# A change to a kernel

A Trainium2 kernel in raw Bass. Each change is traced through the code before it is run; then its result is given, and at the end why.

## The inputs

From the reference program:

~~~python
D_MODEL = 1024
BATCH = 1
SEQ = 256
DEPTH = 1
N_BRANCH = 4
BRANCH_W = D_MODEL // 4
POOL_WINDOWS = (2, 4, 8, 16)
POOL_GROUPS = len(POOL_WINDOWS)
POOL_GW = BRANCH_W // POOL_GROUPS
SG_HEADS = 4
SG_CHUNK = 128
SG_HD = BRANCH_W // SG_HEADS
CONV_WIDTH = 31
ATT_HEADS = 4
ATT_HD = BRANCH_W // ATT_HEADS
ATT_BLOCK = 128
COL_SIZES = (
    BRANCH_W,
    2 * BRANCH_W,
    2 * BRANCH_W,
    BRANCH_W,
    BRANCH_W,
    BRANCH_W,
    ATT_HEADS,
    N_BRANCH * D_MODEL,
)
COL_TOTAL = int(sum(COL_SIZES))
COL_SPLITS = tuple(int(i) for i in np.cumsum(COL_SIZES)[:-1])
N_EXPERTS = 64
TOP_K = 6
N_GROUPS = 8
TOPK_GROUPS = 4
EXPERT_FF = 256
SHARED_FF = 256
ROUTE_SCALE = 2.5
MOE_CHUNK = 128
EPS = 1e-6
N_MOD = 6
kernel_name = "hybrid_pool_sgmlp_conformer_fox_moe_adaln"
_drawn_inputs = setup_inputs
def setup_inputs(seed: int = 0) -> dict:
    key = jax.random.key(seed)
    ks = jax.random.split(key, 32)
    f32 = jnp.float32
    n = lambda i, shape: jax.random.normal(ks[i], shape, dtype=f32)
    L, D, E = DEPTH, D_MODEL, N_EXPERTS
    return {
        "x": n(0, (BATCH, SEQ, D)),
        "c": n(1, (BATCH, D)),
        "w_in": n(2, (L, D, COL_TOTAL)) * D ** -0.5,
        "b_f": 3.0 + 0.5 * n(3, (L, ATT_HEADS)),
        "pool_w": n(4, (L, POOL_GROUPS, POOL_GW, POOL_GW)) * POOL_GW ** -0.5,
        "pool_scale": 1.0 + 0.1 * n(5, (L, BRANCH_W)),
        "sg_ln_g": 1.0 + 0.1 * n(6, (L, BRANCH_W)),
        "sg_ln_b": 0.02 * n(7, (L, BRANCH_W)),
        "sg_w": n(8, (L, SG_HEADS, SG_CHUNK, SG_CHUNK)) * (0.5 * SG_CHUNK ** -0.5),
        "sg_b": 1.0 + 0.1 * n(9, (L, SG_HEADS, SG_CHUNK)),
        "conv_w": n(10, (L, CONV_WIDTH, BRANCH_W)) * CONV_WIDTH ** -0.5,
        "conv_b": 0.02 * n(11, (L, BRANCH_W)),
        "conv_ln_g": 1.0 + 0.1 * n(12, (L, BRANCH_W)),
        "conv_ln_b": 0.02 * n(13, (L, BRANCH_W)),
        "w_branch": n(14, (L, N_BRANCH, BRANCH_W, D)) * BRANCH_W ** -0.5,
        "w_out": n(15, (L, D, D)) * D ** -0.5,
        "mix_norm_g": 1.0 + 0.1 * n(16, (L, D)),
        "ffn_norm_g": 1.0 + 0.1 * n(17, (L, D)),
        "ada_w": n(18, (L, D, N_MOD * D)) * (0.5 * D ** -0.5),
        "ada_b": 0.02 * n(19, (L, N_MOD * D)),
        "router_w": n(20, (L, D, E)) * D ** -0.5,
        "router_bias": 0.01 * n(21, (L, E)),
        "exp_w1": n(22, (L, E, D, EXPERT_FF)) * D ** -0.5,
        "exp_w3": n(23, (L, E, D, EXPERT_FF)) * D ** -0.5,
        "exp_w2": n(24, (L, E, EXPERT_FF, D)) * EXPERT_FF ** -0.5,
        "shared_w1": n(25, (L, D, SHARED_FF)) * D ** -0.5,
        "shared_w3": n(26, (L, D, SHARED_FF)) * D ** -0.5,
        "shared_w2": n(27, (L, SHARED_FF, D)) * SHARED_FF ** -0.5,
        "final_norm_g": 1.0 + 0.1 * n(28, (D,)),
    }
def setup_inputs(seed=0):
    import zlib
    import numpy as np
    out = dict(_drawn_inputs(seed))
    spreads = {}
    factors = {'sg_ln_g': 3.095, 'sg_ln_b': 26.535, 'conv_b': 3.527, 'conv_ln_b': 3.761}
    for name, (base, spread) in spreads.items():
        noise = np.random.default_rng([zlib.crc32(name.encode()), seed]).standard_normal(out[name].shape)
        drawn = base * np.exp(spread * noise) if base else spread * noise
        out[name] = __import__('jax').numpy.asarray(drawn.astype(out[name].dtype))
    for name, factor in factors.items():
        out[name] = (out[name] * factor).astype(out[name].dtype)
    return out
~~~

## The kernel

This version passes the check below. Parts that the changes do not touch are left out, as marked.

~~~python
from contextlib import ExitStack
import concourse.bass as bass
from concourse import mybir
F32 = mybir.dt.float32
I32 = mybir.dt.int32
F32R = mybir.dt.float32r
ALU = mybir.AluOpType
ACT = mybir.ActivationFunctionType
AX = mybir.AxisListType.X
P = 128
D = 1024
T = 256
TB = T // P
KD = D // P
# ... lines 15 to 25 left out
CAP = 32
PAIRS = E // 2
MAX_PASS = P // CAP
# ... lines 29 to 32 left out
RING_PAIRS = 2
SLOTS = 6 * RING_PAIRS
STEPS = PAIRS // RING_PAIRS
GROUP = 4
BODY_PAIRS = 2 * GROUP
BODIES = PAIRS // BODY_PAIRS
BODY_STEPS = BODY_PAIRS // RING_PAIRS
SPLIT = BODIES // 2
SPARE_PAIR = BODY_PAIRS - 1
SPAN = GROUP * P
UNIT = 2048
LOW, HIGH = slice(0, UNIT // 2), slice(UNIT // 2, UNIT)
MIX = ["conv_g", "conv_a", "q", "k", "v", "sg_v", "sg_u", "pool"]
FIRST_READS = 6
# ... lines 47 to 68 left out
C_AT, C_W = {}, 0
# ... lines 70 to 75 left out
P_AT, P_W = {}, 0
# ... lines 77 to 85 left out
def decoder_layer(nc, a, out):
    with ExitStack() as ctx:
# ... lines 88 to 91 left out
        def carver(region, size):
            at = [0]
# ... lines 94 to 190 left out
        y_part = [sb(f"y_part{i}", [P, D], F32R) for i in range(2)]
        take = sb("take", [P, 2, GROUP, TB, 2 * CAP], F32R)
        give = sb("give", [P, 2, P], F32R)
        gate_parts = sb("gate_parts", [P, TB, 2, E], F32R)
        turner = sb("turner", [P, 2, P + 8], F32R)
        turned = const[:, C_AT["inv"]:C_AT["inv"] + 4 * P].rearrange("p (r j s) -> p r j s", r=2, j=2)
        h_part = [sb(f"h_part{i}", [P, TB, KD, P], F32R) for i in range(2)]
        hid_s = router[:, :, :].rearrange("p k e -> p (k e)").rearrange("p (t f) -> p t f", t=TB)
        sc_T = turned[:, 0, :, :]
        y_last = [h_part[i][:, 0, :, :].rearrange("p k q -> p (k q)") for i in range(2)]
        def gathered_at(parity, m, k):
            return xg[:, k // 2, k % 2 * GROUP + m, :] if parity else xg[:, m, k % 2 * GROUP + k // 2, :]
        def gathered_row(parity, k):
            return xg[:, k // 2, k % 2 * GROUP:(k % 2 + 1) * GROUP, :] if parity else xg[:, :, k % 2 * GROUP + k // 2, :]
# ... lines 205 to 221 left out
        bank = [ctx.enter_context(nc.psum_tensor(f"bank{i}", [P, 512], F32)) for i in range(8)]
        B_UNIT = [0, 1]
        B_UNIT_0 = [0, 4]
# ... lines 225 to 232 stand in the diff
        w13_landed = [sem(f"w13_landed{r}") for r in range(RING_PAIRS)]
        w13_low = [sem(f"w13_low{r}") for r in range(RING_PAIRS)]
        w13_half = sem("w13_half")
        w2_last = sem("w2_last")
        spare_landed = sem("spare_landed")
        w2_landed = [sem(f"w2_landed{r}") for r in range(RING_PAIRS)]
        w13_used = [sem(f"w13_used{r}") for r in range(RING_PAIRS)]
        w2_used = [sem(f"w2_used{r}") for r in range(RING_PAIRS)]
        names = """x_in const_in par_in misc_in late_in bias_in v_step a_step p_step
# ... lines 242 to 250 left out
            take_built pair_gates gate_mm slot_gated gathered gath_read first_read sig1_done th_done hid_done turn_done turn_read
            sw2_gated x2_top give_read y0_done y_gated y_top y_low y_high pos_next sum_done x3_sq x3_var x3_rstd last_scaled last_done fin_done stored""".split()
        S = {n: sem(n) for n in names}
        unit_read = [sem(f"unit_read{b}") for b in range(2)]
        def cn(name, lo=0, hi=None):
            at = C_AT[name]
            return const[:, at + lo:at + (CONST[name] if hi is None else hi)]
        def pr(name, lo=0, hi=None):
            at = P_AT[name]
            return par[:, at + lo:at + (PARAM[name] if hi is None else hi)]
# ... lines 261 to 298 left out
        def _(sp):
            sp.dma_start(x_sb[:, :, :], a["x"][0].rearrange("(b p) d -> p b d", p=P)).then_inc(S["x_in"], 16)
            for u in UNITS:
                if u in BEFORE:
                    sp.wait_ge(*used_up(BEFORE[u]))
# ... lines 304 to 307 left out
                sp.dma_start(dst, src).then_inc(landed[SLOT[u]], 16)
            def load_13(r, e, w, it, cols=slice(0, UNIT)):
                sp.dma_start(ring[:, 6 * r + 2 * e + w, cols],
                             w13_src[w][bass.ds(it * (2 * RING_PAIRS) + (2 * r + e), 1), :, cols].rearrange("e p n -> (e p) n"))\
                  .then_inc(w13_low[r] if cols == LOW else w13_landed[r], 16)
            def load_2(r, e, it):
                sp.dma_start(ring[:, 6 * r + 4 + e, :],
                             w2_src[bass.ds(it * (2 * RING_PAIRS) + (2 * r + e), 1)].rearrange("e p n -> (e p) n"))\
                  .then_inc(w2_landed[r], 16)
            def load_pair(r, use, it, halves, first_e=0):
                if isinstance(use, int) and halves and use == 1:
                    sp.wait_ge(w13_half, 1)
                else:
                    sp.wait_ge(w13_used[r], use)
                for cols in ((LOW, HIGH) if halves else (slice(0, UNIT),)):
                    if isinstance(use, int) and use == 1 and cols == HIGH:
                        load_spare_half(1)
                        sp.wait_ge(w13_used[r], use)
                    for e in range(first_e, 2):
                        for w in range(first_e if cols == HIGH else 0, 2):
                            load_13(r, e, w, it, cols)
                sp.wait_ge(w2_used[r], use)
                for e in range(first_e, 2):
                    load_2(r, e, it)
            def load_body(body, of):
                for j in range(BODY_STEPS):
                    for r in range(RING_PAIRS):
                        load_pair(r, body * BODY_STEPS + j, of * BODY_STEPS + j, 2 * j + r >= BODY_PAIRS - 2)
            def load_spare_half(j):
                sp.wait_ge(*[(S["picked_done"], TB), (S["pair_gates"], 1)][j])
                sp.dma_start(spare_half[j], w2_src[2 * SPARE_PAIR][:, j * D:(j + 1) * D]).then_inc(spare_landed, 16)
            for r in range(RING_PAIRS):
                for e in range(2):
                    for w in range(2):
                        sp.wait_ge(*used_up(LAST[6 * r + 2 * e + w]))
                        load_13(r, e, w, 0)
                if r:
                    sp.wait_ge(S["acc_done"], N_GATE)
                    sp.wait_ge(S["x2_done"], 4)
                    sp.wait_ge(S["x2_sq"], 4)
                    for w in range(2):
                        sp.dma_start(spare[:, w, :], w13_src[w][2 * SPARE_PAIR]).then_inc(spare_landed, 16)
                    sp.wait_ge(S["h2_done"], TB)
                    sp.dma_start(scale_f, w13_src[0][2 * SPARE_PAIR + 1][:, HIGH]).then_inc(spare_landed, 16)
                    load_spare_half(0)
                for e in range(2):
                    sp.wait_ge(*used_up(LAST[6 * r + 4 + e]))
                    load_2(r, e, 0)
            for step in range(1, BODY_STEPS):
                for r in range(RING_PAIRS):
                    n = 2 * step + r
                    load_pair(r, step, step, n in (2, SPARE_PAIR - 1, SPARE_PAIR), 1 if n == SPARE_PAIR else 0)
            sp.wait_ge(S["npass_done"], 1)
            more = sp.value_load(n_more[0:1, 0:1], min_val=0, max_val=MAX_PASS - 1)
# ... lines 362 to 381 stand in the diff
                                 w2_src[E - 2 + e].rearrange("p (j d) -> p j d", j=2)[:, :, hf * 512:(hf + 1) * 512])\
                      .then_inc(w2_last if hf else w2_landed[1], 16)
            sp.wait_ge(w13_used[0], more * STEPS + STEPS)
            sp.dma_start(final_g, a["final_norm_g"].rearrange("(o d) -> o d", o=1).partition_broadcast(P)).then_inc(S["final_in"], 16)
            for k in range(4):
                sp.wait_ge(*[(S["fin_done"], k + 1), (S["last_done"], 1)][k == 3])
                tb, hf = 1 - k // 2, k % 2
                sp.dma_start(out[0, tb * P:(tb + 1) * P, hf * 512:(hf + 1) * 512],
                             h2[:, tb, hf * 512:(hf + 1) * 512]).then_inc(S["stored"], 16)
            sp.wait_ge(S["stored"], 64)
# ... lines 392 to 429 left out
        def _(act):
# ... lines 431 to 438 left out
            act.activation(ssq[:, 2:4], ssq[:, 0:2], ACT.Copy, scale=1.0 / D).then_inc(S["x_sq"], 1)
            act.wait_ge(S["x_var"], 1)
            act.activation(rstd[:, 2:4], rstd[:, 0:2], ACT.Sqrt).then_inc(S["x_rstd"], 1)
            for i in range(4):
                act.wait_ge(S["ada_done"], 2 * i + 2)
                act.activation(part[:, i, :], bank[i][:, :], ACT.Copy).then_inc(S["ada_read"], 1)
# ... lines 445 to 459 left out
            act.activation(f_tiles[:, :], bank[7][:, 0:T], ACT.Copy).then_inc(S["f_tiled"], 1)
# ... lines 461 to 489 left out
            def probs_turned(h):
                act.wait_ge(S["pT_done"], h + 1)
                act.activation(prob[:, h, :], bank[4 + h][:, 0:384], ACT.Copy).then_inc(S["pT_read"], 1)
# ... lines 493 to 523 left out
            act.activation(y[:, 3, :, :].rearrange("p j t -> p (j t)"), bank[4][:, :], ACT.Copy).then_inc(S["av_y"], 1)
# ... lines 525 to 533 left out
            for tb in range(TB):
                act.wait_ge(S["prod_done"], 4 * NB + tb + 1)
                for q in range(2):
                    act.activation(merged_T[:, tb, 4 * q:4 * q + 4, :], bank[2 * tb + q][:, :].rearrange("p (k t) -> p k t", k=4), ACT.Copy)\
                       .then_inc(S["mt_read"], 1)
            def square_2(k):
                cols = slice((k % 2) * 512, (k % 2 + 1) * 512)
                act.wait_ge(S["x2_done"], k + 1)
                act.activation(sig[:, k % 2, :], x_sb[:, k // 2, cols], ACT.Square, scale=1.0 / 32, accum_out=ssq[:, 4 + k:5 + k])\
# ... lines 543 to 546 left out
            def h2_turned(tb):
                for q in range(2):
                    act.wait_ge(S["h2T_done"], 2 * tb + q + 1)
                    act.activation(hT[:, 4 * q:4 * q + 4, tb * P:(tb + 1) * P],
                                   bank[OUT_BANK[2 * tb + q]][:, :].rearrange("p (k t) -> p k t", k=4), ACT.Copy)\
                       .then_inc(S["h2T_read"], 1)
            def leading(tb):
                act.activation(h_part[0][:, tb, :, :], h2[:, tb, :].rearrange("p (q k) -> p k q", k=KD), ACT.Copy)\
                   .then_inc(S["part_done"], 1)
            def score_halves(tb):
                act.wait_ge(S["sc_half"], tb + 1)
                act.activation(sc_T[:, tb, 0:P], bank[B_SCORE[tb]][:, 0:P], ACT.Copy).then_inc(S["sc_read"], 1)
# ... lines 559 to 578 left out
            shared_sigmoid(0)
            shared_sigmoid(1)
            for k in (0, 2, 4, 5, 6, 7):
# ... lines 582 to 592 stand in the diff
                   .then_inc(S["turn_read"], 1)
            def leading_y(n, room, y_at):
                for hf in range(2):
# ... lines 596 to 602 stand in the diff
                    def copy_gathered(q):
                        act.wait_ge(S["gathered"], 2 * n + (KD + 1 + q))
                        act.activation(gathered_row(1 - m // GROUP, 2 * (m % GROUP) + q),
                                       bank[B_GATH][:, :].rearrange("p (m s) -> p m s", m=GROUP), ACT.Copy)\
                           .then_inc(S["gath_read"], 1)
                    gated_hidden(n, r, step, B_HID, B_Y[0])
                    if gathers:
                        copy_gathered(0)
                    turned_hidden(n, r, B_HID)
# ... lines 612 to 625 stand in the diff
            act.wait_ge(S["x2_top"], 1)
            act.activation(hidT_s[:, :, :, :].rearrange("p b j t -> p (b j t)"), bank[B_GATH][:, :], ACT.Copy)\
               .then_inc(S["sh_TT"], 1)
            act.wait_ge(S["npass_done"], 1)
            more = act.value_load(n_more[0:1, 0:1], min_val=0, max_val=MAX_PASS - 1)
# ... lines 631 to 637 stand in the diff
                act.activation(h2[:, 0, hf * 512:(hf + 1) * 512], bank[B_OUT[hf]][:, :], ACT.Square, scale=1.0 / 32,
                               accum_out=ssq[:, hf:hf + 1]).then_inc(S["x3_sq"], 1)
            for tb in (1, 0):
# ... lines 641 to 643 left out
            act.activation(h2[:, 0, 512:D], bank[B_OUT[1]][:, :], ACT.Copy, scale=rstd[:, 10:11]).then_inc(S["last_scaled"], 1)
        @block.vector
        def _(dve):
# ... lines 647 to 657 left out
            for i in range(4):
                dve.wait_ge(S["col_done"], i + 1)
                at = slice(4 * (i // 2), 4 * (i // 2) + 4)
                link(dve.tensor_reduce(ada_c[:, i, :], bank[i][:, :].rearrange("p (c q r) -> p c q r", c=4, q=4)[:, :, :, 0],
                                       AX, ALU.add))
                if i % 2 == 0:
                    dve.tensor_tensor(s_c[:, at], ada_c[:, i, :], pr("shift_b")[:, at], ALU.add).then_inc(S["ac_done"], 1)
                else:
                    link(dve.tensor_tensor(ada_c[:, i, :], ada_c[:, i, :], pr("scale_b")[:, at], ALU.add))
                    dve.scalar_tensor_tensor(out=a_c[:, at], in0=ada_c[:, i, :], scalar=1.0, in1=pr("mix_g")[:, at],
# ... lines 668 to 708 left out
            def accumulate(i):
# ... lines 710 to 716 left out
                for q in range(4):
                    at = cact[:, 4 * half + q:4 * half + q + 1]
# ... lines 719 to 816 left out
            def cast_out(m):
                cols = slice((m % 2) * 512, (m % 2 + 1) * 512)
# ... lines 819 to 861 left out
            def residual_2(k):
                tb, cols = k // 2, slice((k % 2) * 512, (k % 2 + 1) * 512)
# ... lines 864 to 869 left out
                dve.tensor_tensor(x_sb[:, tb, cols], x_sb[:, tb, cols], gb[:, :], ALU.add).then_inc(S["x2_done"], 1)
# ... lines 871 to 880 left out
            def trailing(tb):
                dve.wait_ge(S["part_done"], tb + 1)
                dve.tensor_tensor(h_part[1][:, tb, :, :], h2[:, tb, :].rearrange("p (q k) -> p k q", k=KD),
                                  h_part[0][:, tb, :, :], ALU.subtract).then_inc(S["rest_done"], 1)
# ... lines 885 to 933 left out
            def build(m, first, before):
                sl = slice(first, first + 2) if isinstance(first, int) else bass.ds(first, 2)
                if not isinstance(first, int):
                    dve.wait_ge(S["pos_next"], before)
                pp = pos[:, :, sl].unsqueeze(3).to_broadcast([P, TB, 2, CAP])
                dve.tensor_tensor(take[:, m // GROUP, m % GROUP, :, :].rearrange("p t (e s) -> p t e s", e=2), iota_2, pp,
                                  ALU.is_equal).then_inc(S["take_built"], 2)
                dve.wait_ge(S["take_built"], before * 2 + 2)
                dve.tensor_scalar(pos[:, :, sl], pos[:, :, sl], -float(CAP), None, ALU.add).then_inc(S["pos_next"], 1)
            def pair_gates(r, first):
                sl = slice(first, first + 2) if isinstance(first, int) else bass.ds(first, 2)
                dve.tensor_copy(turner[:, r, P:P + 8].rearrange("p (t i e) -> p t i e", t=TB, i=2), gate_parts[:, :, :, sl])\
                   .then_inc(S["pair_gates"], 1)
# ... lines 947 to 959 left out
            for k in (1, 3):
                dve.wait_ge(S["gathered"], k + 1)
                dve.tensor_copy(gathered_row(0, k), bank[B_FIRST[1]][:, :].rearrange("p (m s) -> p m s", m=GROUP))\
                   .then_inc(S["first_read"], 1)
            shared_product(0)
            dve.wait_ge(S["take_built"], 2 * GROUP)
            dve.tensor_scalar(pos[:, :, 0:2 * GROUP], pos[:, :, 0:2 * GROUP], -float(CAP), None, ALU.add)\
               .then_inc(S["pos_next"], GROUP)
            for m in range(GROUP, BODY_PAIRS):
# ... lines 969 to 975 left out
            link(dve.tensor_tensor(gate_parts[:, :, 1, :], gates[:, :, :], gate_parts[:, :, 0, :], ALU.subtract))
            for r in range(2):
                link(dve.tensor_copy(turner[:, r, 0:P], ident))
# ... lines 979 to 989 stand in the diff
                dve.wait_ge(S["sig1_done"], n + 1)
                dve.tensor_tensor(th[:, :], sg1[:, :], bank[hid_at][:, 0:FF], ALU.mult).then_inc(S["th_done"], 1)
                dve.wait_ge(S["th_done"], n + 1)
                dve.wait_ge(S["slot_gated"], 4 * n + 4)
# ... lines 994 to 1000 stand in the diff
                        dve.wait_ge(w2_used[r], step + 1)
                    else:
                        dve.wait_ge(S["y0_done"], n + 1)
                    dve.tensor_tensor(bank[y_at[hf]][:, :], bank[y_at[hf]][:, :], gate_f[:, hf * 512:(hf + 1) * 512], ALU.mult)\
                       .then_inc(S["y_gated"], 1)
                    cols = slice(hf * 512, (hf + 1) * 512)
                    dve.wait_ge(S["y_top"], 2 * n + (hf + 1))
# ... lines 1008 to 1032 stand in the diff
            dve.wait_ge(S["sw2_in"], 16)
            for j in range(2):
                dve.tensor_tensor(shared_w2[:, j * D:(j + 1) * D], shared_w2[:, j * D:(j + 1) * D], gate_f, ALU.mult)\
                   .then_inc(S["sw2_gated"], 1)
            with dve.Fori(1, SPLIT) as use:
                body(use)
            dve.wait_ge(S["npass_done"], 1)
            more = dve.value_load(n_more[0:1, 0:1], min_val=0, max_val=MAX_PASS - 1)
# ... lines 1041 to 1047 stand in the diff
                link(dve.bn_stats(stats[:, hf, :], bank[B_OUT[2 + hf]][:, :]))
            link(dve.bn_aggr(mv[:, 0, :], stats[:, :, :]))
            link(dve.scalar_tensor_tensor(out=rstd[:, 9:10], in0=mv[:, 0, 0:1], scalar=mv[:, 0, 0:1], in1=mv[:, 0, 1:2],
# ... lines 1051 to 1056 left out
            for tb in (1, 0):
                dve.wait_ge(S["x3_rstd"], 2 - tb)
                for hf in range(1 + tb):
                    cols = slice(hf * 512, (hf + 1) * 512)
                    dve.scalar_tensor_tensor(out=h2[:, tb, cols], in0=bank[B_OUT[2 * tb + hf]][:, :], scalar=rstd[:, 10 + tb:11 + tb],
                                             in1=final_g[:, cols], op0=ALU.mult, op1=ALU.mult).then_inc(S["fin_done"], 1)
        @block.tensor
        def _(pe):
            def mm(o, lhsT, rhs, start=True, stop=True):
                return pe.matmul(o, lhsT, rhs, start=start, stop=stop, skip_group_check=True)
# ... lines 1067 to 1069 left out
            def ada(i):
# ... lines 1071 to 1073 left out
                for q in range(4):
                    ins = mm(bank[i // 2][32 * q:32 * q + 32, :], crep[:, 4 * (i % 2) + q, :], w[:, q, :], i % 2 == 0, i % 2 == 1)
# ... lines 1076 to 1081 left out
            def keep_busy(count):
                pe.wait_ge(S["ac_done"], 1)
                for i in range(count):
                    mm(bank[0][:, 256:512], ident, x_sb[:, 0, 0:256])
# ... lines 1086 to 1111 left out
            def forget_sum():
                pe.wait_ge(S["f_tiled"], 1)
                mm(bank[7][0:HEADS, T:2 * T], cn("fold_f"), f_tiles[:, :]).then_inc(S["f_done"], 1)
# ... lines 1115 to 1128 left out
            def logits(h):
                b = bank[4 + h]
                mm(b[:, 0:P], qa[:, h, 0:P], ka[:, h, 0:P])
                mm(b[:, P:P + T], qa[:, h, P:T], ka[:, h, :]).then_inc(S["logits_done"], 1)
# ... lines 1133 to 1285 left out
            def route_sum(tb):
                pe.wait_ge(S["sc_read"], tb + 1)
                mm(bank[B_SCORE[tb]][:, P:P + E], sc_T[:, tb, 0:P], cn("fold")).then_inc(S["sc_mm"], 1)
# ... lines 1289 to 1292 left out
            def shared_hidden(tb, first, last):
                for k in range(first, last):
                    ins = mm(bank[B_SHARED[tb]][:, :].rearrange("p (w f) -> p w f", w=2), hT[:, k, tb * P:(tb + 1) * P],
                             sw13[:, :, k, :], k == 0, k == KD - 1)
                if last == KD:
                    ins.then_inc(S["sh_done"], 1)
            def rank(tb):
                pe.wait_ge(S["picked_done"], tb + 1)
                mm(bank[B_SCORE[tb]][:, 256:256 + E], cn("strict"), picked[:, tb, :])
                mm(bank[B_SCORE[tb]][:, 256 + E:256 + 2 * E], cn("ones", 0, P), picked[:, tb, :]).then_inc(S["rank_done"], 1)
            def gather(group, k, to=B_GATH):
                for tb in range(TB):
                    rows = bank[to][:, :].rearrange("p (m t s) -> p m t s", m=GROUP, t=TB)[:, :, tb, :]
                    for i in range(2):
                        ins = mm(rows, h_part[i][:, tb, k, :], take[:, group, :, tb, :], i == 0, i == 1)
# ... lines 1308 to 1323 left out
            pe.wait_ge(S["take_built"], 2 * GROUP)
            pe.wait_ge(S["rest_done"], TB)
            first_reader = [("gath_read", 1), ("first_read", 1), ("gath_read", 2), ("first_read", 2)]
            first_reader += [("gath_read", c) for c in range(3, FIRST_READS + 1)]
            def first_gather(k):
                if k >= 2:
                    pe.wait_ge(S[first_reader[k - 2][0]], first_reader[k - 2][1])
                gather(0, k, B_FIRST[k % 2])
            for k in range(KD // 2):
                first_gather(k)
            pe.wait_ge(S["npass_done"], 1)
            def scatter(b, hf, start=False, stop=False, room=y_part):
                for i in range(2):
                    for tb in range(TB):
                        side = slice(2 * CAP * tb, 2 * CAP * (tb + 1))
# ... lines 1339 to 1365 stand in the diff
                        for kk in range(KD // 2, KD):
                            first_gather(kk)
                    if first:
                        pe.wait_ge(S[first_reader[k][0]], first_reader[k][1])
                    for q in range(4):
                        side = slice(CAP * q, CAP * (q + 1))
                        if spared and q % 2 and k >= KD // 2:
                            for half, w_k in ((slice(0, FF), spare_w1[:, k - KD // 2, :]), (slice(FF, 2 * FF), w13[:, 1, 1, k, :])):
                                ins = mm(bank[hid_at][side, half], gathered_at(parity, gm, k)[:, side], w_k, False, k == KD - 1)
                            continue
                        w_k = spare_w[:, :, k, :] if spared and q % 2 == 0 else w13[:, q % 2, :, k, :]
                        ins = mm(bank[hid_at][side, :].rearrange("p (w f) -> p w f", w=2),
                                 gathered_at(parity, gm, k)[:, side], w_k, k == 0, k == KD - 1)
                    if first and k == KD // 2 - 1:
                        ins.then_inc(w13_half, 1)
                ins.then_inc(w13_used[r], 1)
            def turn_hidden(n, hid_at):
                pe.wait_ge(S["hid_done"], n + 1)
                for j in range(2):
                    ins = pe.transpose(bank[hid_at][:, j * P:(j + 1) * P], hid[:, j::2], ident)
                ins.then_inc(S["turn_done"], 1)
            def second_half(use, m, hf, y_at):
                r, spared = m % 2, isinstance(use, int) and use * BODY_PAIRS + m == SPARE_PAIR
                for j in range(2):
                    for q in range(4):
                        side = slice(CAP * q, CAP * (q + 1))
                        w2 = spare_half[j] if spared and q % 2 == 0 else ring[:, 6 * r + 4 + q % 2, j * D:(j + 1) * D]
                        ins = mm(bank[y_at[hf]][side, :], turned[:, r, j, side], w2[:, hf * 512:(hf + 1) * 512], j == 0, j == 1)
                ins.then_inc(w2_used[r] if hf else S["y0_done"], 1)
            def second_ready(use, m):
                n, r, step = use * BODY_PAIRS + m, m % 2, use * (BODY_PAIRS // 2) + m // 2
                late = r == SPARE_PAIR % 2 and not (isinstance(use, int) and n < SPARE_PAIR)
                pe.wait_ge(S["turn_read"], n + 1)
# ... lines 1399 to 1405 stand in the diff
                    opening = isinstance(use, int) and n == 1
                    r, gm, parity = m % 2, m % GROUP, m // GROUP
                    if not first and (gathers or m == GROUP):
                        pe.wait_ge(S["gath_read"], 2 * n + FIRST_READS)
                    first_products(use, m, B_HID, B_Y[0])
                    if gm == 0 and gathers:
                        pe.wait_ge(S["take_built"], 2 * n + 4 * GROUP)
                    if first:
                        pe.wait_ge(S["sh_hid"], TB)
                    if gathers:
                        gather(1 - parity, 2 * gm)
                    if not first:
                        scatter(1 - r, 0, opening)
                        pe.wait_ge(S["y_high"], n)
                        scatter(1 - r, 1, opening)
                    turn_hidden(n, B_HID)
                    if gathers:
                        pe.wait_ge(S["gath_read"], 2 * n + (FIRST_READS + 1))
                        gather(1 - parity, 2 * gm + 1)
# ... lines 1425 to 1454 stand in the diff
                body(use)
            pe.wait_ge(S["gath_read"], 2 * BODY_PAIRS * SPLIT + FIRST_READS)
            for tb in range(TB):
                for j in range(2):
                    ins = pe.transpose(bank[B_GATH][:, (2 * tb + j) * P:(2 * tb + j + 1) * P], hid_s[:, tb, j::2], ident)
            ins.then_inc(S["sh_T"], 1)
            for k in range(4):
                tb, hf = k // 2, k % 2
                ins = mm(bank[B_OUT[k]][:, :], ident, x_sb[:, tb, hf * 512:(hf + 1) * 512], False, False)
# ... lines 1464 to 1467 left out
            for k in range(4):
                tb, hf = k // 2, k % 2
                for j in range(2):
                    mm(bank[B_OUT[k]][:, :], hidT_s[:, tb, j, :],
                       shared_w2[:, j * D + hf * 512:j * D + (hf + 1) * 512], False, False)
            more = pe.value_load(n_more[0:1, 0:1], min_val=0, max_val=MAX_PASS - 1)
# ... lines 1474 to 1480 stand in the diff
    i, j = np.arange(P)[:, None], np.arange(P)[None, :]
    c["ident"][:] = i == j
    c["upper"][:] = i <= j
# ... lines 1484 to 1491 left out
    c["iota"][:] = np.arange(CAP)
    c["fold_f"][:] = i % 32 == np.arange(HEADS)
    c["fold"][:] = i % E == np.arange(E)
    c["thr"][:] = [CAP, 2 * CAP, 3 * CAP]
    return np.concatenate([c[n] for n in CONST], 1)
def lay_out(inp):
    import numpy as np
    ada_b = inp["ada_b"][0].reshape(6, KD, P)
    cols = [inp["c"][0].reshape(KD, P).T, inp["mix_norm_g"][0].reshape(KD, P).T, ada_b[0].T, ada_b[1].T]
    cols += [inp[n][0].reshape(2, P).T for n in ("pool_scale", "conv_b", "conv_ln_g", "conv_ln_b")]
    cols.append(inp["conv_w"][0].reshape(TAPS, 2, P).transpose(2, 1, 0).reshape(P, 2 * TAPS))
    b_f = np.zeros((P, 1), np.float32)
    b_f[0:HEADS, 0] = inp["b_f"][0]
    par = np.concatenate(cols + [b_f], 1)
# ... lines 1506 to 1536 left out
~~~

## The check

Each version is built for the chip and then run in the instruction-level simulator with its race detector on. The run must end, and the outputs must be finite and agree with the reference within bounds. A version can fail by a data race, a semaphore race, a deadlock, NaN or inf, wrong values, a read of memory that it has not written, or a refusal by the build. The simulator fills memory that was never written with NaN and refuses most reads of bytes that still belong to an earlier tile.

## Change 1, to the kernel above

~~~diff
--- before.py
+++ after.py
@@ -225,8 +225,7 @@
         B_OUT = [0, 1, 2, 3]
         B_GATH, B_HID, B_Y = 4, 5, [6, 7]
         B_FIRST = [6, 3]
-        B_LAST_HID, B_LAST_GATE = 4, 5
-        B_LAST_Y = [5, 4]
+        B_TURN = [5, 4]
         B_SCORE = [0, 1]
         B_SHARED = [7, 4]
         landed = [sem(f"landed{s}") for s in range(SLOTS)]
@@ -362,20 +361,27 @@
             with sp.Fori(1, more * BODIES + (BODIES - 1)) as b:
                 load_body(b, b % BODIES)
             last = BODIES - 1
-            for j in range(BODY_STEPS - 1):
+            for j in range(BODY_STEPS // 2):
                 for r in range(RING_PAIRS):
                     load_pair(r, (more * BODIES + last) * BODY_STEPS + j, last * BODY_STEPS + j, False)
-            use, it = (more * BODIES + last) * BODY_STEPS + BODY_STEPS - 1, STEPS - 1
-            for r in range(RING_PAIRS):
-                sp.wait_ge(w13_used[r], use)
+            def last_13(m):
+                sp.wait_ge(w13_used[m % 2], (more * BODIES + last) * BODY_STEPS + m // 2)
                 for cols in (LOW, HIGH):
                     for e in range(2):
                         for w in range(2):
-                            load_13(r, e, w, it, cols)
-            sp.wait_ge(w2_used[0], use)
-            for e in range(2):
-                load_2(0, e, it)
-            sp.wait_ge(w2_used[1], use)
+                            load_13(m % 2, e, w, last * BODY_STEPS + m // 2, cols)
+            def last_2(m):
+                sp.wait_ge(w2_used[m % 2], (more * BODIES + last) * BODY_STEPS + m // 2)
+                for e in range(2):
+                    load_2(m % 2, e, last * BODY_STEPS + m // 2)
+            last_13(4)
+            last_13(5)
+            last_2(4)
+            last_13(6)
+            last_2(5)
+            last_13(7)
+            last_2(6)
+            sp.wait_ge(w2_used[1], (more * BODIES + last) * BODY_STEPS + BODY_STEPS - 1)
             for hf in range(2):
                 for e in range(2):
                     sp.dma_start(ring[:, 10 + e, :].rearrange("p (j d) -> p j d", j=2)[:, :, hf * 512:(hf + 1) * 512],
@@ -582,11 +588,11 @@
                 act.wait_ge(S["gathered"], k + 1)
                 act.activation(gathered_row(0, k), bank[B_FIRST[k % 2]][:, :].rearrange("p (m s) -> p m s", m=GROUP), ACT.Copy)\
                    .then_inc(S["gath_read"], 1)
-            def gated_hidden(n, r, step, hid_at, gate_at):
+            def gated_hidden(n, r, step, hid_at, gate_at, col=0):
                 act.wait_ge(w13_used[r], step + 1)
                 act.activation(sg1[:, :], bank[hid_at][:, 0:FF], ACT.Sigmoid).then_inc(S["sig1_done"], 1)
                 act.wait_ge(S["slot_gated"], 4 * n + 4)
-                act.activation(give[:, r, :], bank[gate_at][:, 0:P], ACT.Copy).then_inc(S["give_read"], 1)
+                act.activation(give[:, r, :], bank[gate_at][:, col:col + P], ACT.Copy).then_inc(S["give_read"], 1)
             def turned_hidden(n, r, hid_at):
                 act.wait_ge(S["turn_done"], n + 1)
                 act.activation(turned[:, r, :, :].rearrange("p k s -> p (k s)"), bank[hid_at][:, 0:2 * P], ACT.Copy)\
@@ -596,7 +602,7 @@
                     act.wait_ge(S["y_gated"], 2 * n + (hf + 1))
                     act.activation(room[:, hf * 512:(hf + 1) * 512], bank[y_at[hf]][:, :], ACT.Copy).then_inc(S["y_top"], 1)
             def body(use, final=False):
-                for m in range(BODY_PAIRS - 2 if final else BODY_PAIRS):
+                for m in range(GROUP if final else BODY_PAIRS):
                     n = use * BODY_PAIRS + m
                     r, step = m % 2, use * (BODY_PAIRS // 2) + m // 2
                     gathers = not final or m < GROUP
@@ -612,14 +618,20 @@
                     if gathers:
                         copy_gathered(1)
                     leading_y(n, y_part[0], B_Y)
-            def last_two(use):
-                n, step = use * BODY_PAIRS + (BODY_PAIRS - 2), use * (BODY_PAIRS // 2) + (BODY_STEPS - 1)
-                gated_hidden(n, 0, step, B_HID, B_Y[0])
-                turned_hidden(n, 0, B_HID)
-                gated_hidden(n + 1, 1, step, B_LAST_HID, B_LAST_GATE)
-                turned_hidden(n + 1, 1, B_LAST_HID)
+            def last_four(use):
+                n, step = use * BODY_PAIRS + GROUP, use * (BODY_PAIRS // 2) + GROUP // 2
+                gated_hidden(n, 0, step, B_TURN[0], B_Y[0])
+                turned_hidden(n, 0, B_TURN[0])
+                gated_hidden(n + 1, 1, step, B_TURN[1], B_TURN[0], 256)
                 leading_y(n, y_part[0], B_Y)
-                leading_y(n + 1, y_last[0], B_LAST_Y)
+                turned_hidden(n + 1, 1, B_TURN[1])
+                gated_hidden(n + 2, 0, step + 1, B_TURN[0], B_TURN[1], 256)
+                leading_y(n + 1, y_part[0], B_Y)
+                turned_hidden(n + 2, 0, B_TURN[0])
+                gated_hidden(n + 3, 1, step + 1, B_TURN[1], B_TURN[0], 256)
+                turned_hidden(n + 3, 1, B_TURN[1])
+                leading_y(n + 2, y_part[0], B_Y)
+                leading_y(n + 3, y_last[0], B_TURN)
             with act.Fori(0, SPLIT) as use:
                 body(use)
             act.wait_ge(S["sh_T"], 1)
@@ -631,7 +643,7 @@
             with act.Fori(SPLIT, more * BODIES + (BODIES - 1)) as use:
                 body(use)
             body(more * BODIES + (BODIES - 1), True)
-            last_two(more * BODIES + (BODIES - 1))
+            last_four(more * BODIES + (BODIES - 1))
             act.activation(rstd[:, 4:5], rstd[:, 5:6], ACT.Sqrt).then_inc(S["a_step"], 1)
             for hf in range(2):
                 act.wait_ge(S["sum_done"], hf + 1)
@@ -979,11 +991,11 @@
                 pair_gates(r, 2 * r)
             shared_product(1)
             cast_out(7)
-            def slot_gates(n, r, gate_at):
+            def slot_gates(n, r, gate_at, col=0):
                 dve.wait_ge(S["gate_mm"], n + 1)
                 for tb in range(TB):
                     for e in range(2):
-                        q, at = slice(CAP * (2 * tb + e), CAP * (2 * tb + e + 1)), P + 4 * tb + e
+                        q, at = slice(CAP * (2 * tb + e), CAP * (2 * tb + e + 1)), col + P + 4 * tb + e
                         dve.tensor_reduce(slot_gate[q, r:r + 1], bank[gate_at][q, at:at + 3:2], AX, ALU.add)\
                            .then_inc(S["slot_gated"], 1)
             def hidden(n, r, hid_at):
@@ -994,7 +1006,6 @@
                 dve.scalar_tensor_tensor(out=hid[:, :], in0=th[:, :], scalar=slot_gate[:, r:r + 1],
                                          in1=bank[hid_at][:, FF:2 * FF], op0=ALU.mult, op1=ALU.mult)\
                    .then_inc(S["hid_done"], 1)
-                dve.wait_ge(S["turn_done"], n + 1)
             def split_y(n, r, step, room, y_at):
                 for hf in range(2):
                     if hf:
@@ -1008,25 +1019,37 @@
                     dve.tensor_tensor(room[1][:, cols], bank[y_at[hf]][:, :], room[0][:, cols], ALU.subtract)\
                        .then_inc(S["y_high" if hf else "y_low"], 1)
             def body(use, final=False):
-                for m in range(BODY_PAIRS - 2 if final else BODY_PAIRS):
+                for m in range(GROUP if final else BODY_PAIRS):
                     n = use * BODY_PAIRS + m
                     r = m % 2
                     slot_gates(n, r, B_Y[0])
                     hidden(n, r, B_HID)
+                    dve.wait_ge(S["turn_done"], n + 1)
                     first = (use + 1) % BODIES * (2 * BODY_PAIRS) + 2 * m
                     if not final:
                         build(m, first, n + BODY_PAIRS)
-                    if not final or m < BODY_PAIRS - 2:
-                        pair_gates(r, use % BODIES * (2 * BODY_PAIRS) + 2 * (m + 2) if m < BODY_PAIRS - 2 else first - 2 * (BODY_PAIRS - 2))
+                    pair_gates(r, use % BODIES * (2 * BODY_PAIRS) + 2 * (m + 2) if m < BODY_PAIRS - 2 else first - 2 * (BODY_PAIRS - 2))
                     split_y(n, r, use * (BODY_PAIRS // 2) + m // 2, y_part, B_Y)
-            def last_two(use):
-                n, step = use * BODY_PAIRS + (BODY_PAIRS - 2), use * (BODY_PAIRS // 2) + (BODY_STEPS - 1)
+            def last_four(use):
+                n, step = use * BODY_PAIRS + GROUP, use * (BODY_PAIRS // 2) + GROUP // 2
+                gates_at = use % BODIES * (2 * BODY_PAIRS) + 2 * GROUP
                 slot_gates(n, 0, B_Y[0])
-                hidden(n, 0, B_HID)
-                slot_gates(n + 1, 1, B_LAST_GATE)
-                hidden(n + 1, 1, B_LAST_HID)
+                hidden(n, 0, B_TURN[0])
+                pair_gates(0, gates_at + 4)
+                slot_gates(n + 1, 1, B_TURN[0], 256)
+                dve.wait_ge(S["turn_done"], n + 1)
+                hidden(n + 1, 1, B_TURN[1])
+                pair_gates(1, gates_at + 6)
                 split_y(n, 0, step, y_part, B_Y)
-                split_y(n + 1, 1, step, y_last, B_LAST_Y)
+                slot_gates(n + 2, 0, B_TURN[1], 256)
+                dve.wait_ge(S["turn_done"], n + 2)
+                hidden(n + 2, 0, B_TURN[0])
+                split_y(n + 1, 1, step, y_part, B_Y)
+                slot_gates(n + 3, 1, B_TURN[0], 256)
+                dve.wait_ge(S["turn_done"], n + 3)
+                hidden(n + 3, 1, B_TURN[1])
+                split_y(n + 2, 0, step + 1, y_part, B_Y)
+                split_y(n + 3, 1, step + 1, y_last, B_TURN)
             with dve.Fori(0, 1) as use:
                 body(use)
             dve.wait_ge(S["cast_read"], 8)
@@ -1041,7 +1064,7 @@
             with dve.Fori(SPLIT, more * BODIES + (BODIES - 1)) as use:
                 body(use)
             body(more * BODIES + (BODIES - 1), True)
-            last_two(more * BODIES + (BODIES - 1))
+            last_four(more * BODIES + (BODIES - 1))
             dve.wait_ge(S["final_in"], 16)
             for hf in range(2):
                 dve.wait_ge(S["sum_done"], hf + 1)
@@ -1339,27 +1362,33 @@
                         ins = mm(bank[B_OUT[2 * tb + hf]][:, :], give[side, b, :], room[i][side, hf * 512:(hf + 1) * 512],
                                  start and i == 0, stop and i == 1)
                 return ins
-            def pair_turned(before, n, r, parity, gm, gate_at):
+            def pair_turned(before, n, r, parity, gm, gate_at, col):
                 if before:
                     pe.wait_ge(S["y_low"], n)
                 pe.wait_ge(S["pair_gates"], n + 1)
-                mm(bank[gate_at][:, 0:P + 8], take[:, parity, gm, :, :], turner[:, r, :]).then_inc(S["gate_mm"], 1)
-            def first_products(use, m, hid_at, gate_at, y_free=True):
+                mm(bank[gate_at][:, col:col + P + 8], take[:, parity, gm, :, :], turner[:, r, :]).then_inc(S["gate_mm"], 1)
+            def first_products(use, m, hid_at, gate_at, last=False, turn_at=None):
                 n = use * BODY_PAIRS + m
                 first = isinstance(use, int) and n == 0
                 r, gm, parity = m % 2, m % GROUP, m // GROUP
                 step = use * (BODY_PAIRS // 2) + m // 2
                 spared = isinstance(use, int) and n == SPARE_PAIR
-                halves = m >= BODY_PAIRS - 2 or isinstance(use, int) and n == 2
+                halves = last or m >= BODY_PAIRS - 2 or isinstance(use, int) and n == 2
                 late = r == SPARE_PAIR % 2 and not (isinstance(use, int) and n < SPARE_PAIR)
+                overlapped = turn_at is not None
+                low = use * 64 + (32 if r else 128) + (64 if last and m >= BODY_PAIRS - 2 else 0)
                 if spared:
                     pe.wait_ge(spare_landed, 80)
                 w13 = ring[:, 6 * r:6 * r + 4, :].rearrange("p (e w) (k f) -> p e w k f", e=2, k=KD)
                 for k in range(KD):
                     if k == 0 and halves:
-                        pe.wait_ge(w13_low[r], use * 64 + 32 if m == SPARE_PAIR else use * 64 + 128 if m == SPARE_PAIR - 1 else 64)
-                    if k == (KD - 1 if first else KD // 2):
-                        pair_turned(not first and y_free, n, r, parity, gm, gate_at)
+                        pe.wait_ge(w13_low[r], low if last or m >= BODY_PAIRS - 2 else 64)
+                    if overlapped and k == 2:
+                        turn_hidden(n - 1, turn_at)
+                    if k == (KD - 1 if first else KD // 2 + 1 if overlapped else KD // 2):
+                        if overlapped:
+                            pe.wait_ge(S["turn_read"], n)
+                        pair_turned(not first and not overlapped, n, r, parity, gm, gate_at, 256 if overlapped else 0)
                     if k == (KD // 2 if halves else 0):
                         pe.wait_ge(w13_landed[r], step * 64 + (16 if late else 64))
                     if first and k == KD // 2:
@@ -1399,7 +1428,7 @@
                 pe.wait_ge(S["give_read"], n + 1)
                 pe.wait_ge(w2_landed[r], step * 32 + (16 if late else 32))
             def body(use, final=False):
-                for m in range(BODY_PAIRS - 2 if final else BODY_PAIRS):
+                for m in range(GROUP if final else BODY_PAIRS):
                     n = use * BODY_PAIRS + m
                     gathers = not final or m < GROUP
                     first = isinstance(use, int) and n == 0
@@ -1425,30 +1454,46 @@
                     second_ready(use, m)
                     for hf in range(2):
                         second_half(use, m, hf, B_Y)
-            def last_two(use):
-                m = BODY_PAIRS - 2
-                n = use * BODY_PAIRS + m
-                first_products(use, m, B_HID, B_Y[0])
+            def last_four(use):
+                n = use * BODY_PAIRS + GROUP
+                pe.wait_ge(S["gath_read"], 2 * n + FIRST_READS)
+                first_products(use, GROUP, B_TURN[0], B_Y[0], True)
                 scatter(1, 0)
                 pe.wait_ge(S["y_high"], n)
                 scatter(1, 1)
-                turn_hidden(n, B_HID)
-                pe.wait_ge(S["turn_read"], n + 1)
-                first_products(use, m + 1, B_LAST_HID, B_LAST_GATE, False)
-                turn_hidden(n + 1, B_LAST_HID)
-                second_ready(use, m)
+                first_products(use, GROUP + 1, B_TURN[1], B_TURN[0], True, B_TURN[0])
+                second_ready(use, GROUP)
                 for hf in range(2):
-                    second_half(use, m, hf, B_Y)
-                second_ready(use, m + 1)
-                second_half(use, m + 1, 0, B_LAST_Y)
+                    second_half(use, GROUP, hf, B_Y)
+                pe.wait_ge(S["give_read"], n + 2)
+                first_products(use, GROUP + 2, B_TURN[0], B_TURN[1], True, B_TURN[1])
                 pe.wait_ge(S["y_low"], n + 1)
                 scatter(0, 0)
-                pe.wait_ge(w2_last, 32)
-                second_half(use, m + 1, 1, B_LAST_Y)
                 pe.wait_ge(S["y_high"], n + 1)
                 scatter(0, 1)
+                second_ready(use, GROUP + 1)
                 for hf in range(2):
-                    pe.wait_ge(S["y_high" if hf else "y_low"], n + 2)
+                    second_half(use, GROUP + 1, hf, B_Y)
+                pe.wait_ge(S["give_read"], n + 3)
+                first_products(use, GROUP + 3, B_TURN[1], B_TURN[0], True, B_TURN[0])
+                pe.wait_ge(S["y_low"], n + 2)
+                scatter(1, 0)
+                pe.wait_ge(S["y_high"], n + 2)
+                scatter(1, 1)
+                second_ready(use, GROUP + 2)
+                second_half(use, GROUP + 2, 0, B_Y)
+                turn_hidden(n + 3, B_TURN[1])
+                second_half(use, GROUP + 2, 1, B_Y)
+                second_ready(use, GROUP + 3)
+                second_half(use, GROUP + 3, 0, B_TURN)
+                pe.wait_ge(S["y_low"], n + 3)
+                scatter(0, 0)
+                pe.wait_ge(w2_last, 32)
+                second_half(use, GROUP + 3, 1, B_TURN)
+                pe.wait_ge(S["y_high"], n + 3)
+                scatter(0, 1)
+                for hf in range(2):
+                    pe.wait_ge(S["y_high" if hf else "y_low"], n + 4)
                     scatter(1, hf, stop=True, room=y_last).then_inc(S["sum_done"], 1)
             spare_w = spare[:, :, :].rearrange("p w (k f) -> p w k f", k=KD)
             for use in range(SPLIT):
@@ -1474,7 +1519,7 @@
             with pe.Fori(SPLIT, more * BODIES + (BODIES - 1)) as use:
                 body(use)
             body(more * BODIES + (BODIES - 1), True)
-            last_two(more * BODIES + (BODIES - 1))
+            last_four(more * BODIES + (BODIES - 1))
 def constants():
     import numpy as np
     c = {n: np.zeros((P, w), np.float32) for n, w in CONST.items()}
~~~

### Trace

1. Hunks in order.
 - Banks: `B_TURN = [5, 4]` replaces the `B_LAST_*` names.
 - SP: the last body loads pairs 0..3 whole. Pairs 4..7 go through `last_13` and `last_2` in LOW/HIGH halves (`w13_low`, `w13_landed`, `w2_landed`).
 - ACT: `gated_hidden` gains `col`. `body(final)` stops at m=3, and `last_four` handles pairs 4..7 with banks 5/4, `give`, `turned`, `y_part`, `y_last`.
 - DVE: `slot_gates` gains `col`, the `turn_done` wait moves out of `hidden`, and there is a `last_four`.
 - PE: `pair_turned` gains `col`; `first_products` gains `last` and `turn_at`, doing the previous pair's transpose at k=2 and the gate matmul at k=5. `last_four` has a new order.

2. SP counts. Let u be the last body and n0 = 8u+4. Are the `w13_low` thresholds right? For r=0, pair 2 of body 0 adds 64 and pair 6 of each earlier body adds 64, giving 64u+64 before the last body. Pair 4 brings 64u+128, which is `low` with r=0. Pair 6 brings 64u+192, matching the added 64. For r=1, body 0's pair 7 starts at e=1 and gives 32, so the total before is 64u-32. Pair 5 brings 64u+32 and pair 7 64u+96. All four agree.

3. Could SP block PE? `last_13(6)` needs `w13_used[0]` from pair 4, whose weights are issued by `last_13(4)`. `last_2(5)` follows `last_13(6)` and needs only pair 3's second half. `last_13(7)` needs pair 5's first products; `last_2(6)` needs pair 4's second half, which uses `last_2(4)`. PE does pair 4's second half before pair 6's first products. No cycle is found here.

4. `pair_gates`. The two start-up calls plus one per body pair give n0+2 after m=3. `pair_gates(0, gates_at + 4)` and `pair_gates(1, gates_at + 6)` raise it to n0+4. Offsets 8+4=12 and 8+6=14 are 2*6 and 2*7. Each overwrite of `turner[:, r]` follows a `slot_gates` that waited for the `gate_mm` reading the old value. That closes.

5. PSUM for pair 5. Bank 5 holds pair 4's hidden values. At k=2 `turn_hidden(n - 1, turn_at)` waits `hid_done` n0+1, after ACT's sigmoid and DVE's two reads. At k=5 `turn_read` >= n0+1 comes before the gate matmul into bank 5 columns 256:392. Do ACT and DVE then read bank 5 together? `act.wait_ge(S["slot_gated"], 4 * n + 4)` puts the ACT copy after all four reductions, and DVE's next reads are in bank 4. PE rewrites bank 5 for pair 6 only after `give_read` n0+2. Bank 4 is free of gathers by `gath_read` 2*n0+6.

6. Single buffers. `hid` for pair 5 is written after `turn_done` n0+1, and likewise for pairs 6 and 7, so removing the wait from `hidden` is made up outside. `sg1` for pair n+1 follows `turned_hidden(n)` on ACT, and its `turn_done` implies `hid_done` and so `th_done`. `y_part` for n0 is refilled after `y0_done` n0+1, later on PE than the two scatters of n0-1; the Trainium skill's TensorE page states that matmuls start and complete in program order. These hold.

7. `give` has two slots, `give[:, r, :]`. Who still reads slot 0 when pair 6 writes it? Reader: `scatter(0, 0)` and `scatter(0, 1)` for pair 4 take `give[side, b, :]` with b=0. In PE's `last_four` they stand after `first_products(use, GROUP + 2, B_TURN[0], B_TURN[1], True, B_TURN[1])`. Writer: ACT's `gated_hidden(n + 2, 0, step + 1, B_TURN[0], B_TURN[1], 256)` does `act.activation(give[:, r, :], ...)` with r=0.

8. What holds that writer back?
 - `w13_used[0]` >= step+2 is raised by the last matmul of pair 6's first products, before the scatters in PE order.
 - `slot_gated` >= 4*(n0+2)+4 comes from DVE's `slot_gates(n + 2, 0, B_TURN[1], 256)`, which waits `gate_mm` n0+3, issued at k=5 of those same products.
 - Earlier on ACT, `turned_hidden(n + 1, ...)` waits `turn_done` n0+2 from k=2 of the same products. `leading_y(n, ...)` waits `y_gated` for pair 4, from DVE after pair 4's second half.

 None of these increments comes at or after either scatter.

9. Does an order exist the other way, by the scatter's own waits? The scatters wait `y_low` and `y_high` n0+1, from DVE's `split_y(n, 0, ...)`, which stands before `slot_gates(n + 2, ...)` on DVE. That bounds the scatter's start only. After the last product, ACT does one 128x256 sigmoid and may then copy into `give[:, 0, :]`, while PE has eight 512-column matmuls reading it. No wait separates them.

10. Was it safe in `body`? There pair n's first products are followed by `scatter(1 - r, ...)`, while ACT writes `give[:, r, :]`. Pair n-2's scatter ran in iteration n-1, before pair n's first products, so `w13_used` covered it. The new order delays the scatter by one more pair, to behind the same-parity first products. With these waits, two slots then no longer suffice.

11. The same happens for slot 1: PE runs `first_products(use, GROUP + 3, ...)` and then `scatter(1, 0)` for pair 5, while `gated_hidden(n + 3, 1, ...)` writes `give[:, 1, :]` with only `w13_used[1]` and `slot_gated` behind it.

12. Remaining places, briefly. `turned[:, 0]` for pair 6 is written after a transpose inside pair 7's products, later than pair 4's second half. Bank 6 for pair 4 is released by `y_low` n0, `give_read` n0+1 and the split; bank 7 by `y_high`. Pair 7's output banks 5 and 4 are free after `give_read` and `turn_read` n0+4. The ACT, DVE and PE orders chain without a cycle: `give_read` n0+3 precedes pair 7's products, whose k=2 lets `turned_hidden(n + 2, ...)` go on. Columns 256:392 fit in a 512-column bank.

13. Weighing. No build fault and no deadlock shows in the printed lines. The unordered ACT write against the PE read of `give[:, 0, :]` exists on every schedule and is met first, at pair 6 of the last body; slot 1 repeats it at pair 7. Wrong values could follow from pair 4 being scattered with pair 6's matrix, but the race detector should report the conflict first. A data race is forecast.

Verdict before the run: it fails with a data race (chance of passing: 5 in 100).

### Result

The version failed with a data race.

~~~text
RaceCondition: Single-core race (core 0)
WRITE(give) without proper synchronization with prior op READ(give) which is PE instruction #2573, but this WRITE is only synchronized with PE instructions through #2566.
Prior Instruction I-6871 :  PE Matmult out=[dt.float32@bank1_set:[[512, 128], [1, 512]]] in=[dt.float32r@y_part1_set+512:[[1024, 64], [1, 512]], dt.float32r@give_set:[[256, 64], [1, 128]]] start_tensor_calc=False stop_tensor_calc=False tile_size=(64, 128) tile_position=(0, 0) 
Current Instruction I-1546 : ACT Activation wait:S[slot_gated]>=R[Activation_tmp_1543] out=[dt.float32r@give_set:[[256, 128], [1, 128]]] in=[dt.float32@bank4_set+256:[[512, 128], [1, 128]], 0, 1, 0] func=ActivationFunctionType.Copy  update:S[give_read]++1
~~~

## Trying a fix

Step 9 found it, and step 11 its twin. I-1546 is pair 6's `give` copy from `bank4`+256; I-6871 is pair 4's `scatter(0, 1)`. The copy must wait for PE work behind that scatter: `y0_done` of the preceding pair, already counted, serves both slots.

~~~diff
--- before.py
+++ after.py
@@ -593,4 +593,6 @@
                 act.activation(sg1[:, :], bank[hid_at][:, 0:FF], ACT.Sigmoid).then_inc(S["sig1_done"], 1)
                 act.wait_ge(S["slot_gated"], 4 * n + 4)
+                if col:
+                    act.wait_ge(S["y0_done"], n)
                 act.activation(give[:, r, :], bank[gate_at][:, col:col + P], ACT.Copy).then_inc(S["give_read"], 1)
             def turned_hidden(n, r, hid_at):
~~~

`y0_done` reaches n in the second half of pair n-1, which PE issues after the scatters of pair n-2, so both slots are free when rewritten. The new risk is a deadlock. That second half needs `turn_read` and `give_read` n, both raised earlier on ACT, and splits that DVE runs before it needs this copy; no cycle appears. Pair 5 also waits, needlessly but safely. A hidden second fault in left-out lines is the remaining risk. Chance of passing: 89 in 100.

The patched version passed the check.

The run confirms that the patched version passes the simulator's check; it was not run on a chip. The fault is cured with more order than needed: pair 5's copy waits too, and pairs 6 and 7 lose the overlap of their `give` copy with the first half of the preceding pair's `second_half`. "The copy must wait" holds for two slots; a slot per pair would also do. Slot 1's wait was not tested alone.

## Why change 1 failed

The deciding rule comes from the message and the code: a write must be ordered after the earlier reads of the same bytes. In `body`, the `w13_used` wait gave that order only through PE's program order, with the older scatter ahead of the products.

A chip could be harmed too: the Trainium skill's overview says engines run in parallel and synchronize only through semaphores. This is not run.

The trace in hindsight. Steps 7 to 9 decided it, and step 10 names the protection in `body` correctly. Step 1 is wrong in one detail of SP: `last_2` loads the second weights of pairs 4, 5 and 6 whole, and those of pair 7 go through the four copies after it, counted on `w2_landed[1]` and `w2_last`. Recounts hold: `w13_low` before the last body is 64u+64 for r=0 and 32+64(u-1) = 64u-32 for r=1; the gate matmul stands at k=5, and `gate_mm` is n0+3. Step 11's second fault, slot 1 at pair 7, stands in the failing version though the message does not reach it; the patched version lacks it, since `if col:` holds for pair 7 and its copy waits for `y0_done` n0+3, which PE raises after pair 5's scatters. The passing run keeps the change's banks, its `hid` and `y_part` handling and its SP order, and so supports steps 2 to 6 and 12 in the simulator, for the patched version with its added wait.

To carry over. When a software pipeline is reordered so that a consumer moves behind a later producer stage, recount the slots of each rotating buffer, and check that the overwriting engine waits, directly or through a chain of waits, on an increment carried by the last read itself or by a later compute instruction or drain of the reading engine, not on one that merely used to follow it.
